# First-layer token statistics computed from the feature-major input, with the token-major load moved later

A Trainium2 kernel in raw Bass, reviewed for correctness before it was run.

## The reference

~~~python
import math
import jax, jax.numpy as jnp
from jax import lax
import numpy as np
D_MODEL = 2048
BATCH = 1
SEQ = 256
DEPTH = 2
HEAD_DIM = 128
N_MIX_HEADS = D_MODEL // HEAD_DIM
A_HEADS = 3 * N_MIX_HEADS // 4
A_WIDTH = A_HEADS * HEAD_DIM
B_GROUPS = N_MIX_HEADS - A_HEADS
B_GROUP_DIM = HEAD_DIM
B_WIDTH = B_GROUPS * B_GROUP_DIM
EVEN_IN_WIDTH = 3 * A_WIDTH + B_WIDTH
DILATED_CONFIGS = ((128, 1), (512, 4), (2048, 16))
C_HEADS = D_MODEL // (2 * HEAD_DIM)
C_QK_WIDTH = C_HEADS * 2 * HEAD_DIM
C_V_DIM = 2 * HEAD_DIM
ODD_IN_WIDTH = 2 * C_QK_WIDTH + C_HEADS * C_V_DIM
D_FF = 4 * D_MODEL
NUM_BUCKETS = 32
MAX_DISTANCE = 1024
BIAS_HEADS = A_HEADS + C_HEADS
Q_BLOCK = 128
NORM_EPS = 1e-6
NEG_INF = -1e30
N_EVEN = (DEPTH + 1) // 2
N_ODD = DEPTH // 2
kernel_name = "hybrid_dilated_fourier_diffattn_encoder"
def rmsnorm(x, g):
    xf = x.astype(jnp.float32)
    y = xf * lax.rsqrt(jnp.mean(xf * xf, axis=-1, keepdims=True) + NORM_EPS)
    return (y * g.astype(jnp.float32)).astype(x.dtype)
def t5_bucket(rel):
    half = NUM_BUCKETS // 2
    base = jnp.where(rel > 0, half, 0)
    n = jnp.abs(rel)
    max_exact = half // 2
    nf = jnp.maximum(n, 1).astype(jnp.float32)
    large = max_exact + (jnp.log(nf / max_exact) / math.log(MAX_DISTANCE / max_exact)
                         * (half - max_exact)).astype(jnp.int32)
    large = jnp.minimum(large, half - 1)
    return base + jnp.where(n < max_exact, n, large)
def dilated_branch(q, k, v, table_a, window, dil):
    B, S, H, Dh = q.shape
    half = window // (2 * dil)
    qb = half
    L = S // dil
    nb = -(-L // qb)
    Lp = nb * qb
    def to_cls(t):
        t = t.reshape(B, L, dil, H, Dh).transpose(0, 2, 1, 3, 4)
        return jnp.pad(t, ((0, 0), (0, 0), (0, Lp - L), (0, 0), (0, 0)))
    def band(t):
        tp = jnp.pad(t, ((0, 0), (0, 0), (qb, qb), (0, 0), (0, 0)))
        tp = tp.reshape(B, dil, nb + 2, qb, H, Dh)
        return jnp.concatenate([tp[:, :, :-2], tp[:, :, 1:-1], tp[:, :, 2:]], axis=3)
    qblk = to_cls(q).reshape(B, dil, nb, qb, H, Dh)
    kband = band(to_cls(k))
    vband = band(to_cls(v)).astype(jnp.float32)
    qi = jnp.arange(qb)
    kj = jnp.arange(3 * qb)
    rel = kj[None, :] - qb - qi[:, None]
    t_key = jnp.arange(nb)[:, None] * qb + kj[None, :] - qb
    key_ok = (t_key >= 0) & (t_key < L)
    mask = (jnp.abs(rel) <= half)[None] & key_ok[:, None, :]
    bias = table_a.astype(jnp.float32)[t5_bucket(rel * dil)].transpose(2, 0, 1)
    logits = jnp.einsum('bcnqhd,bcnkhd->bcnhqk', qblk, kband).astype(jnp.float32)
    logits = logits * (1.0 / math.sqrt(Dh)) + bias[None, None, None]
    logits = jnp.where(mask[None, None, :, None], logits, NEG_INF)
    m = jnp.max(logits, axis=-1, keepdims=True)
    p = jnp.exp(logits - m)
    den = jnp.sum(p, axis=-1)
    o = jnp.einsum('bcnhqk,bcnkhd->bcnqhd', p, vband)
    o = o / den.transpose(0, 1, 2, 4, 3)[..., None]
    lse = (m[..., 0] + jnp.log(den)).transpose(0, 1, 2, 4, 3)
    o = o.reshape(B, dil, Lp, H, Dh)[:, :, :L].transpose(0, 2, 1, 3, 4).reshape(B, S, H, Dh)
    lse = lse.reshape(B, dil, Lp, H)[:, :, :L].transpose(0, 2, 1, 3).reshape(B, S, H)
    return o, lse
def dilated_attention(q, k, v, table_a):
    outs, lses = [], []
    for window, dil in DILATED_CONFIGS:
        o, l = dilated_branch(q, k, v, table_a, window, dil)
        outs.append(o)
        lses.append(l)
    w = jax.nn.softmax(jnp.stack(lses, axis=0), axis=0)
    return jnp.sum(w[..., None] * jnp.stack(outs, axis=0), axis=0)
def fourier_mix(u, w_f):
    B, S, _ = u.shape
    g = u.reshape(B, S, B_GROUPS, B_GROUP_DIM).astype(jnp.float32)
    f = jnp.fft.fft2(g, axes=(1, 3), norm='ortho').real
    return jnp.einsum('bsgc,gce->bsge', f, w_f.astype(jnp.float32)).reshape(B, S, B_WIDTH)
def even_mixer(h, w_in, w_f, w_out, table):
    B, S, _ = h.shape
    proj = h @ w_in
    qa = proj[..., :A_WIDTH].reshape(B, S, A_HEADS, HEAD_DIM)
    ka = proj[..., A_WIDTH:2 * A_WIDTH].reshape(B, S, A_HEADS, HEAD_DIM)
    va = proj[..., 2 * A_WIDTH:3 * A_WIDTH].reshape(B, S, A_HEADS, HEAD_DIM)
    ub = proj[..., 3 * A_WIDTH:]
    oa = dilated_attention(qa, ka, va, table[:, :A_HEADS]).reshape(B, S, A_WIDTH)
    ob = fourier_mix(ub, w_f)
    return jnp.concatenate([oa, ob], axis=-1).astype(h.dtype) @ w_out
def diff_attention(h, w_qkv, w_out, lq1, lk1, lq2, lk2, subln_g, table, layer_idx):
    B, S, _ = h.shape
    lambda_init = 0.8 - 0.6 * math.exp(-0.3 * layer_idx)
    proj = h @ w_qkv
    q = proj[..., :C_QK_WIDTH].reshape(B, S, C_HEADS, 2, HEAD_DIM)
    k = proj[..., C_QK_WIDTH:2 * C_QK_WIDTH].reshape(B, S, C_HEADS, 2, HEAD_DIM)
    v = proj[..., 2 * C_QK_WIDTH:].reshape(B, S, C_HEADS, C_V_DIM).astype(jnp.float32)
    f32 = jnp.float32
    lam = (jnp.exp(jnp.sum(lq1.astype(f32) * lk1.astype(f32)))
           - jnp.exp(jnp.sum(lq2.astype(f32) * lk2.astype(f32))) + lambda_init)
    table_c = table[:, A_HEADS:].astype(f32)
    nqb = S // Q_BLOCK
    qblocks = jnp.moveaxis(q.reshape(B, nqb, Q_BLOCK, C_HEADS, 2, HEAD_DIM), 1, 0)
    kpos = jnp.arange(S)
    scale = 1.0 / math.sqrt(HEAD_DIM)
    def one_block(args):
        qb, i = args
        qpos = i * Q_BLOCK + jnp.arange(Q_BLOCK)
        rel = kpos[None, :] - qpos[:, None]
        bias = table_c[t5_bucket(rel)].transpose(2, 0, 1)
        logits = jnp.einsum('bqhcd,bkhcd->bhcqk', qb, k).astype(f32) * scale
        p = jax.nn.softmax(logits + bias[None, :, None], axis=-1)
        a = p[:, :, 0] - lam * p[:, :, 1]
        return jnp.einsum('bhqk,bkhe->bqhe', a, v)
    o = lax.map(one_block, (qblocks, jnp.arange(nqb)))
    o = jnp.moveaxis(o, 0, 1).reshape(B, S, C_HEADS, C_V_DIM)
    o = rmsnorm(o, subln_g) * (1.0 - lambda_init)
    return o.reshape(B, S, C_HEADS * C_V_DIM).astype(h.dtype) @ w_out
def sqrelu_mlp(h, w1, w2):
    return jnp.square(jax.nn.relu(h @ w1)) @ w2
def setup_inputs(seed: int = 0) -> dict:
    key = jax.random.key(seed)
    ks = jax.random.split(key, 20)
    f32 = jnp.float32
    nrm = lambda k, shape, s: jax.random.normal(k, shape, f32) * s
    return {
        'x': nrm(ks[0], (BATCH, SEQ, D_MODEL), 1.0),
        'norm_mix_g': 1.0 + nrm(ks[1], (DEPTH, D_MODEL), 0.02),
        'norm_ffn_g': 1.0 + nrm(ks[2], (DEPTH, D_MODEL), 0.02),
        'norm_final_g': 1.0 + nrm(ks[3], (D_MODEL,), 0.02),
        'rel_bias_table': nrm(ks[4], (NUM_BUCKETS, BIAS_HEADS), 0.3),
        'w_in_even': nrm(ks[5], (N_EVEN, D_MODEL, EVEN_IN_WIDTH), D_MODEL ** -0.5),
        'w_fnet': nrm(ks[6], (N_EVEN, B_GROUPS, B_GROUP_DIM, B_GROUP_DIM), B_GROUP_DIM ** -0.5),
        'w_out_even': nrm(ks[7], (N_EVEN, D_MODEL, D_MODEL), D_MODEL ** -0.5),
        'w_qkv_odd': nrm(ks[8], (N_ODD, D_MODEL, ODD_IN_WIDTH), D_MODEL ** -0.5),
        'lambda_q1': nrm(ks[9], (N_ODD, HEAD_DIM), 0.1),
        'lambda_k1': nrm(ks[10], (N_ODD, HEAD_DIM), 0.1),
        'lambda_q2': nrm(ks[11], (N_ODD, HEAD_DIM), 0.1),
        'lambda_k2': nrm(ks[12], (N_ODD, HEAD_DIM), 0.1),
        'subln_g': 1.0 + nrm(ks[13], (N_ODD, C_V_DIM), 0.02),
        'w_out_odd': nrm(ks[14], (N_ODD, D_MODEL, D_MODEL), D_MODEL ** -0.5),
        'w_ff1': nrm(ks[15], (DEPTH, D_MODEL, D_FF), D_MODEL ** -0.5),
        'w_ff2': nrm(ks[16], (DEPTH, D_FF, D_MODEL), 0.5 * D_FF ** -0.5),
    }
def reference(x, norm_mix_g, norm_ffn_g, norm_final_g, rel_bias_table, w_in_even, w_fnet,
              w_out_even, w_qkv_odd, lambda_q1, lambda_k1, lambda_q2, lambda_k2, subln_g,
              w_out_odd, w_ff1, w_ff2):
    for i in range(DEPTH):
        h = rmsnorm(x, norm_mix_g[i])
        j = i // 2
        if i % 2 == 0:
            x = x + even_mixer(h, w_in_even[j], w_fnet[j], w_out_even[j], rel_bias_table)
        else:
            x = x + diff_attention(h, w_qkv_odd[j], w_out_odd[j], lambda_q1[j], lambda_k1[j],
                                   lambda_q2[j], lambda_k2[j], subln_g[j], rel_bias_table, i)
        x = x + sqrelu_mlp(rmsnorm(x, norm_ffn_g[i]), w_ff1[i], w_ff2[i])
    return rmsnorm(x, norm_final_g)
_drawn_inputs = setup_inputs
def setup_inputs(seed=0):
    import zlib
    import numpy as np
    out = dict(_drawn_inputs(seed))
    spreads = {}
    factors = {'norm_mix_g': 3.287,
     'norm_ffn_g': 3.589,
     'norm_final_g': 8.68,
     'lambda_q1': 3.092,
     'subln_g': 35.814,
     'lambda_q2': 3.531}
    for name, (base, spread) in spreads.items():
        noise = np.random.default_rng([zlib.crc32(name.encode()), seed]).standard_normal(out[name].shape)
        drawn = base * np.exp(spread * noise) if base else spread * noise
        out[name] = __import__('jax').numpy.asarray(drawn.astype(out[name].dtype))
    for name, factor in factors.items():
        out[name] = (out[name] * factor).astype(out[name].dtype)
    return out
~~~

## The kernel before

This version passed the check below.

Parts that the change does not touch are left out, as marked.

~~~python
from contextlib import ExitStack
import math
import numpy as np
import concourse.bass as bass
from concourse import mybir
F32 = mybir.dt.float32
F32R = mybir.dt.float32r
ALU = mybir.AluOpType
ACT = mybir.ActivationFunctionType
AX_X = mybir.AxisListType.X
P = 128
D = 2048
SEQ = 256
KT = D // P
QT = SEQ // P
A_HEADS, GROUPS, C_HEADS = 12, 4, 8
HEADS = A_HEADS + C_HEADS
BUCKETS = 32
FF_CHUNKS = 4
EPS = 1e-6
SCALE = 1.0 / math.sqrt(P)
LAMBDA_INIT = 0.8 - 0.6 * math.exp(-0.3 * 1)
LINE = 2 * SEQ
HALF = KT // 2 * P
RAW_SLOTS = 4
RING = 4
WIDE = 4 * P
COL_GROUPS = D // WIDE
OPEN = 4
N0 = 2 * OPEN
OPEN_RING = RING * HALF // WIDE
CHUNKS = ((0, 1), (1, 2), (2, 3), (3, 4), (4, 5), (5, 6), (6, 8), (8, 10), (10, 12), (12, 14), (14, 16))
CHUNK_OF = {lo: c for c, (lo, hi) in enumerate(CHUNKS)}
WARM = 10
# ... lines 35 to 45 left out
UNITS = U_FF1 + 2 * KT * FF_CHUNKS
# ... lines 47 to 64 left out
G_LAST = G_FF1 + COL_GROUPS * (FF_CHUNKS - 1)
# ... lines 66 to 71 left out
SQUARES = QT * COL_GROUPS
BIAS_FIRST = 4
Y_DVE = ((0, D // 2, D), (1, 6 * P, 11 * P), (1, 11 * P, D))
Y_ACT = ((0, 0, D // 2), (1, 0, 6 * P))
def trunk(nc, first_x, x_fm, x_tok, opening, weights, final_gain, subln, lambdas, positions, w_fnet,
          channel_dft, position_dft, identity, out):
    ctx = ExitStack()
    with ctx:
        def sb(name, shape, dt=F32):
            return ctx.enter_context(nc.sbuf_tensor(name, shape, dt))
        def pb(name, shape):
            return ctx.enter_context(nc.psum_tensor(name, shape, F32))
        def sem(name):
            return ctx.enter_context(nc.semaphore(name))
# ... lines 86 to 110 left out
        lam_diff = sb("lam_diff", [P, 1])
        neg_lam = sb("neg_lam", [P, 1])
        pos_dft = sb("pos_dft", [P, QT, 2, SEQ])
        ch_map = sb("ch_map", [P, GROUPS, 2, P])
        mixed = sb("mixed", [P, QT, 2 * P])
        ident = sb("ident", [P, P])
        ones = sb("ones", [P, P])
        minus_half = sb("minus_half", [P, 2])
        first_act = sb("first_act", [P, 1])
        copied = sb("copied", [P, SEQ])
        summed = head[:, 4 * KT:]
        relu = sb("relu", [P, SEQ])
        square = sb("square", [P, SEQ])
        proj_full = relu
        squares_out = mixed[:].rearrange("p t c -> p (t c)")
        first_squares_out = mid[:, 0:2, :].rearrange("p k c -> p (k c)")
        rstd = sb("rstd", [P, SEQ])
        token_parts = sb("token_parts", [P, QT, COL_GROUPS + 1])
        mean_sq = sb("mean_sq", [P, QT])
        rstd_col = sb("rstd_col", [P, QT])
        q_t = sb("q_t", [P, 2, SEQ], F32R)
        k_t = sb("k_t", [P, 2, SEQ], F32R)
        logits = sb("logits", [P, 2, QT, SEQ])
        probs = logits
        wf = logits[:, 1, :, :].rearrange("p t (g e) -> p (t g) e", e=P)
        ch_dft = logits[:, 0, :, 0:P]
        u_all = pos_dft[:, 1, :, :].rearrange("p t c -> p (t c)")
        u_t, u_middle = u_all[:, 0:SEQ], u_all[:, SEQ + 1:SEQ + 1 + P]
        u_fold = logits[:, 1, 1, :].rearrange("p (r t) -> p r t", r=2)
        mixed_fold = mixed[:, 0, :].rearrange("p (r e) -> p r e", r=2)
        row_max = sb("row_max", [P, 2, QT])
# ... lines 142 to 166 left out
        bias_line = nc.dram_tensor("bias_line", (HEADS, LINE), F32, kind="Internal").ap()
        raw_landed = [sem(f"raw_landed{i}") for i in range(RAW_SLOTS)]
        open_landed = [sem(f"open_landed{c}") for c in range(len(CHUNKS))]
        x_landed = [sem(f"x_landed{c}") for c in range(len(CHUNKS))]
        tokens_landed = [sem(f"tokens_landed{t}") for t in range(QT)]
        open_hi, open_lo, open_used = sem("open_hi"), sem("open_lo"), sem("open_used")
        hi_ready, lo_ready = sem("hi_ready"), sem("lo_ready")
        w_used = sem("w_used")
        acc_free = sem("acc_free")
        copy_ready = sem("copy_ready")
        scaled = sem("scaled")
        squared = sem("squared")
        mid_hi, mid_ready = sem("mid_hi"), sem("mid_ready")
        gx_hi, gx_ready = sem("gx_hi"), sem("gx_ready")
        first_rows_done, last_rows_done = sem("first_rows_done"), sem("last_rows_done")
        x_done, turned = sem("x_done"), sem("turned")
        sq_done = sem("sq_done")
        mean_ready, inv_ready = sem("mean_ready"), sem("inv_ready")
        bcast_ready, rstd_ready = sem("bcast_ready"), sem("rstd_ready")
        v_first_done, v_hi_ready, v_split = sem("v_first_done"), sem("v_hi_ready"), sem("v_split")
        scores_ready, scores_read = sem("scores_ready"), sem("scores_read")
        max_done, neg_ready, exp_done = sem("max_done"), sem("neg_ready"), sem("exp_done")
        soft_steps, attn_ready = sem("soft_steps"), sem("attn_ready")
        qk_hi, qk_ready = sem("qk_hi"), sem("qk_ready")
        pt_ready, pt_copied, pt_split = sem("pt_ready"), sem("pt_copied"), sem("pt_split")
        o_ready = sem("o_ready")
        osq_done, omean_ready = sem("osq_done"), sem("omean_ready")
        oinv_ready, onorm_ready, ot_ready = sem("oinv_ready"), sem("onorm_ready"), sem("ot_ready")
        u_steps, u_folded = sem("u_steps"), sem("u_folded")
        mix1_ready, mix_copied, mix2_ready = sem("mix1_ready"), sem("mix_copied"), sem("mix2_ready")
        small_landed, tab_landed, dft_landed = sem("small_landed"), sem("tab_landed"), sem("dft_landed")
        pos_landed = sem("pos_landed")
# ... lines 199 to 218 left out
        block = ctx.enter_context(nc.Block())
        @block.sync
        def _(sp):
            def load(u, o=0):
                slot = u % RAW_SLOTS
                if u < OPEN + RAW_SLOTS and isinstance(o, int):
                    sp.wait_ge(open_lo, RAW_SLOTS * (slot + 1))
                else:
                    sp.wait_ge(lo_ready, 2 * (u - RAW_SLOTS + 1) - N0 + 2 * o)
                sp.dma_start(raw[:, slot, :], weights[u - OPEN + o]).then_inc(raw_landed[slot], 16)
            for c, (lo, hi) in enumerate(CHUNKS):
                if c != 1:
                    sp.dma_start(raw_open[:, lo:hi, :], opening[:, lo:hi, :]).then_inc(open_landed[c], 16)
                if c:
                    sp.dma_start(x_first[:, lo:hi, :], x_fm[:, lo:hi, :]).then_inc(x_landed[c], 16)
            for t in range(QT):
                load(OPEN + t)
                sp.dma_start(x[:, t, :], x_tok[:, t, :]).then_inc(tokens_landed[t], 16)
            load(6)
            sp.wait_ge(line_stored, 16)
            load_bias(sp, bias_first, 0, 0, BIAS_FIRST)
            for u in range(7, OPEN + 2 * RAW_SLOTS):
                load(u)
            load_bias(sp, bias_rest, BIAS_FIRST, BIAS_FIRST, A_HEADS)
            with sp.Fori(2, UNITS // RAW_SLOTS - 1) as i:
                for s in range(RAW_SLOTS):
                    load(RAW_SLOTS + s, RAW_SLOTS * i)
            for i, rows in enumerate(Y_DVE):
                sp.wait_ge(y_ready, i + 1)
                store_rows(sp, *rows)
            sp.wait_ge(y_stored, 16 * len(Y_DVE + Y_ACT))
        @block.gpsimd
        def _(pool):
            pool.memset(ones[:], 1.0)
            pool.memset(token_parts[:, :, 2:COL_GROUPS], 0.0)
            pool.memset(token_parts[:, :, COL_GROUPS:], EPS)
            pool.memset(minus_half[:], -0.5).then_inc(ones_ready, 1)
            pool.wait_ge(open_lo, KT // 2)
            pool.dma_start(ident[:], identity).then_inc(small_landed, 16)
            pool.dma_start(lam_in[:], lambdas).then_inc(small_landed, 16)
            pool.dma_start(sub_gain_in[:], subln).then_inc(small_landed, 16)
            pool.wait_ge(open_lo, KT)
            for t in range(QT):
                pool.wait_ge(tokens_landed[t], 16)
            pool.dma_start(wf[:], w_fnet.rearrange("g c e -> c g e")).then_inc(dft_landed, 16)
            pool.dma_start(ch_dft, channel_dft).then_inc(dft_landed, 16)
            pool.dma_start(pos_dft[:, 0, :, :], position_dft).then_inc(pos_landed, 16)
            pool.wait_ge(ones_ready, 1)
            def token_inverse(n):
                pool.wait_ge(mean_ready, n + 1)
                pool.tensor_tensor(rstd_col[:], mean_sq[:], minus_half[:], ALU.pow).then_inc(inv_ready, 1)
            token_inverse(N_MIX0)
            token_inverse(N_FFN0)
            token_inverse(N_MIX1)
            with pool.Fori(0, C_HEADS) as h:
                pool.wait_ge(omean_ready, h + 1)
                pool.tensor_tensor(o_inv[:], o_mean[:], minus_half[:], ALU.pow).then_inc(oinv_ready, 1)
            pool.wait_ge(o_ready, HEADS)
            pool.dma_start(gain_row, bass.AP(final_gain.tensor, 0, [[0, P], [1, D]])).then_inc(gain_row_landed, 16)
            token_inverse(N_FFN1)
            for t in range(QT):
                pool.wait_ge(mean_ready, N_FINAL + t + 1)
                pool.tensor_tensor(rstd_col[:, t:t + 1], mean_sq[:, t:t + 1], minus_half[:, t:t + 1], ALU.pow
                                   ).then_inc(inv_ready, 1)
        @block.scalar
        def _(act):
# ... lines 285 to 298 left out
            def narrow(u, w, o=0, ow=0, before=(), first=(), second=()):
# ... lines 300 to 306 left out
                for step in second:
                    step()
            def quarter(u, o=0, before=(), first=(), second=(), split=True):
                for step in before:
                    step()
# ... lines 312 to 319 left out
            def hi_gx(n, k, source):
                act.activation(gx[:, k, 0:SEQ], source, ACT.Copy, scale=gain[:, n, bass.ts(k, 1)]).then_inc(gx_hi, 1)
            def square_tokens(count, t, g):
                if count:
                    act.wait_ge(sq_done, count)
                act.activation(squares_out, x[:, t, columns(g)], ACT.Square, scale=1.0 / math.sqrt(D), accum_out=token_parts[:, t, g:g + 1]
                               ).then_inc(sq_done, 1)
            def squares(n, group, g):
                def step():
# ... lines 329 to 338 left out
            def values_hi(layer, group, count):
                def step():
                    act.wait_ge(inv_ready, (N_MIX0, N_MIX1)[layer] + 1)
                    for t in range(QT):
                        if t == 0:
# ... lines 344 to 348 left out
                        act.activation(v_of(group)[:, 0, t, :], v_banks[layer][t], ACT.Copy,
                                       scale=rstd_col[:, t:t + 1]).then_inc(v_hi_ready, 1)
                return step
            def exps(m, s, heads_before):
                def step():
                    act.wait_ge(neg_ready, s + 1)
                    act.wait_ge(attn_ready, QT * heads_before)
                    for t in range(QT):
                        act.activation(probs[:, m, t, :], logits[:, m, t, :], ACT.Exp, bias=neg_max[:, m, t:t + 1],
                                       accum_out=row_sum[:, m, t:t + 1]).then_inc(exp_done, 1)
                return step
            def copy_attn(n):
# ... lines 361 to 376 left out
            for k in range(KT):
                if k in CHUNK_OF and k:
                    act.wait_ge(x_landed[CHUNK_OF[k]], 16)
                if k == 0:
                    open_hi_part(k)
                    act.wait_ge(x_landed[0], 16)
                    hi_gx(N_MIX0, k, summed)
                else:
                    hi_gx(N_MIX0, k, x_first[:, k, :])
                    open_hi_part(k)
                if k == 3:
                    act.wait_ge(line_ready, 1)
                    act.activation(line, scores_flat[0][0:HEADS, :], ACT.Copy).then_inc(line_copied, 1)
                    act.wait_ge(line_copied, 1)
                    act.dma_start(bias_line, line).then_inc(line_stored, 16)
            def first_squares(t):
                act.wait_ge(tokens_landed[t], 16)
                for g in range(2):
                    if t or g:
                        act.wait_ge(sq_done, COL_GROUPS // 2 * (2 * t + g))
                    act.activation(first_squares_out, x[:, t, g * D // 2:(g + 1) * D // 2], ACT.Square,
                                   scale=1.0 / math.sqrt(D), accum_out=token_parts[:, t, g:g + 1]
                                   ).then_inc(sq_done, COL_GROUPS // 2)
            split_hi(8)
            split_hi(9)
            first_squares(0)
            split_hi(10)
            split_hi(11)
            first_squares(1)
            def copy_maps():
                act.wait_ge(map_ready, 1)
                act.activation(ch_map[:, :, 0, :], ps_o[:].rearrange("p (g e) -> p g e", g=GROUPS), ACT.Copy)
                act.activation(ch_map[:, :, 1, :], attn_flat.rearrange("p (g e) -> p g e", g=GROUPS), ACT.Copy
                               ).then_inc(map_copied, 1)
            def exp_lambdas():
                act.wait_ge(lam_sum_ready, 1)
                act.activation(lam_exp[:], ps_aux[:, 0:2], ACT.Exp).then_inc(lam_exp_ready, 1)
            def hi_att0(h):
                def step():
                    act.wait_ge(o_ready, h + 1)
                    act.activation(mid[:, h, 0:SEQ], ps_o[:, 0:SEQ], ACT.Copy).then_inc(mid_hi, 1)
                return step
            def copy_mixed(g):
                def step():
# ... lines 421 to 424 left out
            def hi_mix(g):
                def step():
                    act.wait_ge(mix2_ready, g + 1)
                    act.activation(mid[:, A_HEADS + g, 0:SEQ], ps_aux[:, 0:SEQ], ACT.Copy).then_inc(mid_hi, 1)
                return step
            for h in range(A_HEADS):
# ... lines 431 to 465 left out
            def hidden(u, w, m, f, k, o=0, ow=0, om=0, of=0):
                def hi_hidden():
                    act.wait_ge(squared, k + 1 + om)
                    act.activation(mid[:, f + of, 0:SEQ], square[:], ACT.Copy).then_inc(mid_hi, 1)
                narrow(u, w, o, ow, second=[hi_hidden])
            def group(u, G, g, m, w, o=0, oG=0, om=0):
                for q in range(4):
                    quarter(u + q, o)
# ... lines 474 to 477 left out
            def o_squares(h):
                def step():
# ... lines 480 to 482 left out
                    else:
                        act.wait_ge(sq_done, SQUARES * (N_MIX1 + 1))
                    for t in range(QT):
                        act.activation(o_sq[:, t, :], ps_o[:, t * SEQ:(t + 1) * SEQ], ACT.Square,
                                       accum_out=o_sum[:, t:t + 1]).then_inc(osq_done, 1)
                return step
            def hi_att1(h):
                def step():
                    act.wait_ge(ot_ready, h + 1)
                    for j in range(2):
                        act.activation(mid[:, 2 * h + j, 0:SEQ], attn_flat[:, j * SEQ:(j + 1) * SEQ], ACT.Copy,
                                       scale=sub_gain[:, j:j + 1]).then_inc(mid_hi, 1)
                return step
            for q in range(4):
# ... lines 497 to 543 left out
        def _(dve):
# ... lines 545 to 549 left out
            def narrow(u, w, evac, o=0, before=(), first=(), second=()):
# ... lines 551 to 557 left out
                for step in second:
                    step()
            def quarter(u, o=0, before=(), first=(), second=(), split=True):
                for step in before:
                    step()
# ... lines 563 to 570 left out
            def sum_product(w, ow=0):
                dve.wait_ge(copy_ready, w + 1 + ow)
                if w:
                    dve.wait_ge(scaled, w + ow)
                dve.tensor_tensor(summed, acc[w % 2][:, 0:SEQ], copied[:], ALU.add).then_inc(acc_free, 1)
                dve.wait_ge(acc_free, w + 1 + ow)
            def heads_part(w, dst, n, scale=1.0):
                def step():
                    sum_product(w)
# ... lines 580 to 589 left out
            def fourier_part(w, g):
                def step():
# ... lines 592 to 596 left out
                    dve.wait_ge(u_steps, 2)
                    dve.tensor_tensor(u_fold[:, 0, :], u_all[:, 0:P], u_all[:, SEQ:P:-1], ALU.add).then_inc(u_folded, 1)
                    dve.tensor_tensor(u_fold[:, 1, 1:], u_all[:, 1:P], u_all[:, SEQ - 1:P:-1], ALU.subtract
                                      ).then_inc(u_folded, 1)
# ... lines 601 to 604 left out
                dve.scalar_tensor_tensor(gx[:, k, SEQ:], source, gain[:, n, bass.ts(k, 1)],
                                         gx[:, k, 0:SEQ].bitcast(F32), ALU.mult, ALU.subtract).then_inc(gx_ready, 1)
            def turned_lo(n, g):
                def step():
                    for j in range(WIDE // P):
                        k = WIDE // P * g + j
                        lo_gx(n, k, turned_tile(j), k + 1 - j % 2)
                return step
            def add_group(u_last, G, g, banks, o=0, oG=0):
                def step():
                    for t in range(QT):
                        if t == 0:
                            dve.wait_ge(first_rows_done, G + 1 + oG)
                        else:
                            dve.wait_ge(w_used, 2 * u_last + 2 - N0 + 2 * o)
                        dve.tensor_tensor(x[:, t, columns(g)], x[:, t, columns(g)], banks[g][t], ALU.add
                                          ).then_inc(x_done, 1)
                return step
            def token_stats(n):
                def step():
                    dve.wait_ge(sq_done, SQUARES * (n + 1))
                    dve.tensor_reduce(mean_sq[:], token_parts[:], AX_X, ALU.add).then_inc(mean_ready, 1)
                return step
            def token_rstd(n):
                def step():
                    dve.wait_ge(bcast_ready, n + 1)
                    dve.tensor_copy(rstd[:], spread_bank[n][:, 0:SEQ]).then_inc(rstd_ready, 1)
                    dve.wait_ge(rstd_ready, n + 1)
                return step
            def values_lo(layer, group, count):
                def step():
# ... lines 636 to 659 left out
                                      ALU.subtract).then_inc(pt_split, 1)
                return step
            def open_lo_part(k):
                dve.wait_ge(open_hi, k + 1)
                dve.tensor_tensor(lo_open[:, k % OPEN_RING, :], raw_open[:, k, :],
                                  hi_open[:, k % OPEN_RING, :].bitcast(F32), ALU.subtract).then_inc(open_lo, 1)
            open_lo_part(0)
            lo_gx(N_MIX0, 0, summed, 0)
            for k in range(1, KT):
                lo_gx(N_MIX0, k, x_first[:, k, :], k)
                open_lo_part(k)
            dve.wait_ge(ones_ready, 1)
            dve.wait_ge(small_landed, 16 * 3)
            dve.tensor_tensor(lam_prod[:], lam_in[:, 0:4:2], lam_in[:, 1:4:2], ALU.mult).then_inc(lam_steps, 1)
            dve.tensor_scalar(sub_gain[:], sub_gain_in[:], 1.0 - LAMBDA_INIT, None, ALU.mult).then_inc(lam_steps, 1)
            split_lo(8)
            split_lo(9)
            split_lo(10)
            split_lo(11)
            token_stats(N_MIX0)()
            def negative_lambda():
                dve.wait_ge(lam_exp_ready, 1)
                dve.tensor_tensor(lam_diff[:], lam_exp[:, 1:2], lam_exp[:, 0:1], ALU.subtract).then_inc(lam_steps, 1)
                dve.wait_ge(lam_steps, 3)
                dve.tensor_scalar(neg_lam[:], lam_diff[:], -LAMBDA_INIT, None, ALU.add).then_inc(lam_steps, 1)
            def normalise(h):
                def step():
                    dve.wait_ge(exp_done, QT * (h + 1))
                    if h:
                        dve.wait_ge(attn_ready, QT * h)
                    dve.reciprocal(row_inv[:, 0, :], row_sum[:, 0, :]).then_inc(soft_steps, 1)
                    dve.wait_ge(soft_steps, h + 1)
                    if h:
                        dve.wait_ge(pt_ready, h)
                    for t in range(QT):
                        dve.tensor_scalar(attn[:, t, :], probs[:, 0, t, :], row_inv[:, 0, t:t + 1], None, ALU.mult
                                          ).then_inc(attn_ready, 1)
                return step
# ... lines 698 to 754 left out
            def hidden(u, w, m, f, k, o=0, ow=0, om=0, of=0):
# ... lines 756 to 766 left out
                narrow(u, w, evac, o, first=[] if n is None else [token_rstd(n)], second=[lo_hidden])
            def group(u, G, g, m, w, o=0, oG=0, om=0):
                for q in range(4):
                    quarter(u + q, o, first=[add_group(u + 3, G, g, chunk_banks, o, oG)] if q == 3 else [])
# ... lines 771 to 774 left out
            def combine(h):
                def step():
# ... lines 777 to 788 left out
                    for t in range(QT):
                        dve.scalar_tensor_tensor(attn[:, t, :], probs[:, 1, t, :], lam_inv[:, t:t + 1],
                                                 part0[:, t, :], ALU.mult, ALU.add).then_inc(attn_ready, 1)
                return step
            def head_norm(h):
# ... lines 794 to 870 left out
            for t in range(QT):
# ... lines 872 to 874 left out
                gained(t, last)
                dve.wait_ge(sq_done, SQUARES * N_FINAL + QT * last + t + 1)
                dve.tensor_reduce(mean_sq[:, t:t + 1], token_parts[:, t:t + 1, :], AX_X, ALU.add
                                  ).then_inc(mean_ready, 1)
                dve.wait_ge(inv_ready, N_FINAL + t + 1)
                dve.wait_ge(y_gained, QT * last + t + 1)
# ... lines 881 to 885 left out
        def _(pe):
            def narrow_half(n, w, kts, o=0, hooks=None, tile_count=None):
                hooks = hooks or {}
                pe.wait_ge(lo_ready, n + 1 - N0 + 2 * o)
                for j, kt in enumerate(kts):
# ... lines 891 to 896 left out
                    if j % 2:
                        for i in (j - 1, j):
                            ins = pe.matmul(acc[w % 2][:, SEQ:], w_lo[:, n % RING, i * P:(i + 1) * P],
                                            gx[:, kts[i], 0:SEQ], start=False, stop=kts[i] == KT - 1)
                ins.then_inc(w_used, 1)
                for step in hooks.get(KT // 2, ()):
                    step()
            FIRST, SECOND = range(0, KT // 2), range(KT // 2, KT)
            def narrow(u, w, o=0, ow=0, hooks=({}, {}), tile_count=None):
                if w > 1:
                    pe.wait_ge(acc_free, w - 1 + ow)
                narrow_half(2 * u, w, FIRST, o, hooks[0], tile_count)
                narrow_half(2 * u + 1, w, SECOND, o, hooks[1], tile_count)
            def wide_half(n, part, q, operand, banks, o=0, free=(), between=(), done=None, order=range(KT)):
                pe.wait_ge(lo_ready, n + 1 - N0 + 2 * o)
                for t in range(QT):
# ... lines 913 to 924 left out
                    if t == 0 and done is not None:
                        ins.then_inc(done, 1)
                ins.then_inc(w_used, 1)
            def quarter(u, q, operand, banks, done, o=0, free=(), tiles=None, middle=(), late=(), after=(),
                        order=range(KT)):
                for part in range(2):
# ... lines 931 to 937 left out
            def added(count):
                def step():
                    pe.wait_ge(x_done, count)
                return step
            def values_quarter(layer, group, count, u, q, **hooks):
                def split(t):
                    def step():
# ... lines 945 to 948 left out
            def spread(n):
                def step():
                    pe.wait_ge(inv_ready, n + 1)
                    for t in range(QT):
                        ins = pe.matmul(spread_bank[n][:, t * P:(t + 1) * P],
                                        rstd_col[:, t:t + 1].to_broadcast([P, P]), ident[:], start=True, stop=True)
                    ins.then_inc(bcast_ready, 1)
                return step
            def turn_group(n, group, g):
                def step():
# ... lines 959 to 961 left out
                    for j in range(WIDE // P):
                        cols = slice((WIDE // P * g + j) * P, (WIDE // P * g + j + 1) * P)
                        for t in range(QT):
                            ins = pe.transpose(turned_tile(j)[:, t * P:(t + 1) * P], x[:, t, cols], ident[:])
                    ins.then_inc(turned, 1)
                return step
            def split_matmul(out, lhsT, rhs, start, stop):
# ... lines 969 to 971 left out
            def scores(m, qk, read):
                def step():
# ... lines 974 to 976 left out
                    for t in range(QT):
                        ins = split_matmul(ps_scores[m][:, t, :], lambda a: q_t[:, a, t * P:(t + 1) * P],
                                           lambda b: k_t[:, b, :], True, True)
                    ins.then_inc(scores_ready, 1)
                return step
            def turn_attn(n):
                def step():
# ... lines 984 to 990 left out
                    for kt in range(QT):
                        for t in range(QT):
                            ins = pe.transpose(ps_attn_t[:, kt, t * P:(t + 1) * P], attn[:, t, kt * P:(kt + 1) * P],
                                               ident[:])
                    ins.then_inc(pt_ready, 1)
                return step
            def attend0(h):
                def step():
# ... lines 999 to 1004 left out
                    for kt in range(QT):
                        ins = split_matmul(ps_o[:, 0:SEQ], lambda a: v[:, a, kt, part * P:(part + 1) * P],
                                           lambda b: attn_t[:, b, kt, :], kt == 0, kt == QT - 1)
                    ins.then_inc(o_ready, 1)
                return step
            def mix_channels(g):
                def step():
# ... lines 1012 to 1016 left out
                    pe.matmul(scores_flat[1][:, 0:P], u_fold[:, 0, :], ch_map[:, g, 0, :], start=True, stop=True)
                    pe.matmul(scores_flat[1][:, P:2 * P], u_fold[:, 1, :], ch_map[:, g, 1, :], start=True, stop=False)
                    pe.matmul(scores_flat[1][:, P:2 * P], u_middle, ch_map[:, g, 0, :], start=False,
                              stop=True).then_inc(mix1_ready, 1)
                return step
            def mix_positions(g):
                def step():
                    pe.wait_ge(mix_copied, g + 1)
                    if g:
                        pe.wait_ge(mid_ready, MADE0[A_HEADS + g - 1] + 1)
                    else:
                        pe.wait_ge(pos_landed, 16)
                    for r in range(2):
                        ins = pe.matmul(ps_aux[:, 0:SEQ], mixed_fold[:, r, :], pos_dft[:, 0, r, :], start=r == 0,
                                        stop=r == 1)
                    ins.then_inc(mix2_ready, 1)
                return step
            def bias_rows():
                pe.wait_ge(tab_landed, 16)
                pe.matmul(scores_flat[0][0:HEADS, :], tab, one_hot, start=True, stop=True).then_inc(line_ready, 1)
            def group_maps():
                pe.wait_ge(dft_landed, 16 * 2)
                for r, bank in enumerate((ps_o[:], attn_flat)):
                    ins = pe.matmul(bank, ch_dft[:, r, :], wf.rearrange("p g e -> p (g e)"), start=True, stop=True)
                ins.then_inc(map_ready, 1)
            def lambda_sums():
                pe.wait_ge(lam_steps, 1)
                pe.wait_ge(rstd_ready, N_MIX0 + 1)
                pe.matmul(ps_aux[:, 0:2], ones[:], lam_prod[:], start=True, stop=True).then_inc(lam_sum_ready, 1)
            pe.wait_ge(ones_ready, 1)
            for _ in range(WARM):
                pe.matmul(ps_aux[:, 0:P], ones[:], ones[:], start=True, stop=True)
            for kt in range(KT):
                w, w_rest = hi_open[:, kt % OPEN_RING, :], lo_open[:, kt % OPEN_RING, :]
# ... lines 1051 to 1054 left out
                    pe.matmul(v_banks[0][t], hi[t], w, start=kt == 0, stop=False)
                pe.wait_ge(open_lo, kt + 1)
                pe.wait_ge(gx_ready, kt + 1)
                for t in range(QT):
                    pe.matmul(v_banks[0][t], hi[t], w_rest, start=False, stop=False)
                    ins = pe.matmul(v_banks[0][t], lo[t], w, start=False, stop=kt == KT - 1)
                    if t == 0 and kt == KT - 1:
                        ins.then_inc(v_first_done, 1)
                ins.then_inc(open_used, 1)
                if kt == 1:
                    bias_rows()
            pe.wait_ge(small_landed, 16 * 3)
            for h in range(A_HEADS):
                u, w, g = head0_unit(h), head0_narrow(h), h - MIX_HEAD0
                if h == 0:
                    narrow(u, w)
                    narrow(u + 1, w + 1, hooks=({4: [spread(N_MIX0)]}, {4: [group_maps]}))
                    pe.wait_ge(line_copied, 1)
                elif g > 0:
                    narrow(u, w, hooks=({}, {4: [mix_channels(g - 1), turn_attn(h - 1)], 8: [mix_positions(g - 1)]}))
                    narrow(u + 1, w + 1, hooks=({}, {4: [attend0(h - 1)]}))
                else:
                    narrow(u, w, hooks=({}, {4: [turn_attn(h - 1)]}))
                    narrow(u + 1, w + 1, hooks=({}, {4: [attend0(h - 1)]}))
                if g >= 0:
                    narrow(u + 2, w + 2, hooks=({8: [scores(0, 2 * h + 2, h)]}, {}))
                else:
                    group = h // V_HEADS0 + 1
                    values_quarter(0, group, group, u + 2, h % V_HEADS0,
                                   middle=[scores(0, 2 * h + 2, h)] + ([lambda_sums] if h == 0 else []))
            none = dict()
            def wide_stage(u0, g0, n, banks, free, m, hooks=(none,) * 4, order=range(KT)):
                for g in range(COL_GROUPS):
                    for q in range(4):
# ... lines 1089 to 1111 left out
            def hidden(u, w, m, f, k, o=0, ow=0, om=0, of=0):
# ... lines 1113 to 1118 left out
                narrow(u, w, hooks=({4: [turn_group(n, group - 1, COL_GROUPS - 1)]}, {4: [spread(n)]}),
                       tile_count=KT * n)
            def group(u, G, g, m, w, o=0, oG=0, om=0):
                def banks_free():
                    pe.wait_ge(x_done, QT * (G - 1) + QT * oG)
                    if g == 1:
                        pe.wait_ge(acc_free, w + om)
# ... lines 1126 to 1136 left out
            def attend1(h):
                def step():
# ... lines 1139 to 1142 left out
                    for t in range(QT):
                        for kt in range(QT):
                            ins = split_matmul(ps_o[:, t * SEQ:(t + 1) * SEQ],
                                               lambda a: attn_t[:, a, kt, t * P:(t + 1) * P],
                                               lambda b: v[:, b, kt, part * 2 * P:(part + 1) * 2 * P],
                                               kt == 0, kt == QT - 1)
                    ins.then_inc(o_ready, 1)
                return step
            def turn_output(h):
                def step():
                    pe.wait_ge(onorm_ready, QT * (h + 1))
                    for j in range(2):
                        for t in range(QT):
                            ins = pe.transpose(attn_flat[:, j * SEQ + t * P:j * SEQ + (t + 1) * P],
                                               o_norm[:, t, j * P:(j + 1) * P], ident[:])
                    ins.then_inc(ot_ready, 1)
                return step
            def scores1(m, h):
                return scores(m, 2 * A_HEADS + 4 * h + 2 * m + 2, A_HEADS + 2 * h)
            def values1(group, u, q, **hooks):
                if q == 3:
                    pe.wait_ge(gx_ready, KT * N_MIX1 + KT)
# ... lines 1165 to 1206 left out
            for t in range(QT):
                bank, done = ffn_banks[COL_GROUPS - 1][t], (first_rows_done, last_rows_done)[t]
                for part in range(RING):
# ... lines 1210 to 1212 left out
                    for i in range(2):
# ... lines 1214 to 1217 left out
                        ins = pe.matmul(bank, lo, w_hi[:, n % RING, cols], start=False, stop=tile == KT - 1)
                ins.then_inc(done, 1)
def feed_forward(eng, layer, hidden, group):
    u0, w0, g0 = (U_FF0, U_FF1)[layer], (W_FF0, W_FF1)[layer], (G_FF0, G_FF1)[layer]
# ... lines 1222 to 1291 left out
def kernel(x, norm_mix_g, norm_ffn_g, norm_final_g, rel_bias_table, w_in_even, w_fnet, w_out_even, w_qkv_odd,
# ... lines 1293 to 1315 left out
    aps = {name: nc.dram_tensor(f"{name}_dram", a.shape, mybir.dt.from_np(a.dtype), kind="ExternalInput").ap()
           for name, a in arrays.items()}
    out = nc.dram_tensor("out_dram", (SEQ, D), F32, kind="ExternalOutput").ap()
# ... lines 1319 to 1322 left out
~~~

## The change

The first RMS norm's mean squares no longer need the token-major copy of the input. ScalarE squares the feature-major tiles already resident in `x_first` into the still-unused `x` buffer, VectorE folds the blocks to one `[P, SEQ]` tile, and TensorE sums over partitions with a ones column. The token-major load of `x` is then deferred until the scratch use ends, which frees DMA time in the opening for weights and the Fourier constants. The first residual adds wait for that load.

~~~diff
--- before.py
+++ after.py
@@ -122,9 +122,9 @@
         relu = sb("relu", [P, SEQ])
         square = sb("square", [P, SEQ])
         proj_full = relu
         squares_out = mixed[:].rearrange("p t c -> p (t c)")
-        first_squares_out = mid[:, 0:2, :].rearrange("p k c -> p (k c)")
+        x_squares = x[:].rearrange("p t (b c) -> p (t b) c", b=2)
         rstd = sb("rstd", [P, SEQ])
         token_parts = sb("token_parts", [P, QT, COL_GROUPS + 1])
         mean_sq = sb("mean_sq", [P, QT])
         rstd_col = sb("rstd_col", [P, QT])
@@ -179,8 +179,9 @@
         mid_hi, mid_ready = sem("mid_hi"), sem("mid_ready")
         gx_hi, gx_ready = sem("gx_hi"), sem("gx_ready")
         first_rows_done, last_rows_done = sem("first_rows_done"), sem("last_rows_done")
         x_done, turned = sem("x_done"), sem("turned")
+        x_folded, sums_ready = sem("x_folded"), sem("sums_ready")
         sq_done = sem("sq_done")
         mean_ready, inv_ready = sem("mean_ready"), sem("inv_ready")
         bcast_ready, rstd_ready = sem("bcast_ready"), sem("rstd_ready")
         v_first_done, v_hi_ready, v_split = sem("v_first_done"), sem("v_hi_ready"), sem("v_split")
@@ -230,17 +231,19 @@
                 if c != 1:
                     sp.dma_start(raw_open[:, lo:hi, :], opening[:, lo:hi, :]).then_inc(open_landed[c], 16)
                 if c:
                     sp.dma_start(x_first[:, lo:hi, :], x_fm[:, lo:hi, :]).then_inc(x_landed[c], 16)
-            for t in range(QT):
-                load(OPEN + t)
-                sp.dma_start(x[:, t, :], x_tok[:, t, :]).then_inc(tokens_landed[t], 16)
-            load(6)
+            for u in range(OPEN, 7):
+                load(u)
             sp.wait_ge(line_stored, 16)
             load_bias(sp, bias_first, 0, 0, BIAS_FIRST)
             for u in range(7, OPEN + 2 * RAW_SLOTS):
                 load(u)
+            sp.wait_ge(sq_done, SQUARES)
             load_bias(sp, bias_rest, BIAS_FIRST, BIAS_FIRST, A_HEADS)
+            sp.wait_ge(sums_ready, 1)
+            for t in range(QT):
+                sp.dma_start(x[:, t, :], x_tok[:, t, :]).then_inc(tokens_landed[t], 16)
             with sp.Fori(2, UNITS // RAW_SLOTS - 1) as i:
                 for s in range(RAW_SLOTS):
                     load(RAW_SLOTS + s, RAW_SLOTS * i)
             for i, rows in enumerate(Y_DVE):
@@ -249,18 +252,15 @@
             sp.wait_ge(y_stored, 16 * len(Y_DVE + Y_ACT))
         @block.gpsimd
         def _(pool):
             pool.memset(ones[:], 1.0)
-            pool.memset(token_parts[:, :, 2:COL_GROUPS], 0.0)
             pool.memset(token_parts[:, :, COL_GROUPS:], EPS)
             pool.memset(minus_half[:], -0.5).then_inc(ones_ready, 1)
             pool.wait_ge(open_lo, KT // 2)
             pool.dma_start(ident[:], identity).then_inc(small_landed, 16)
             pool.dma_start(lam_in[:], lambdas).then_inc(small_landed, 16)
             pool.dma_start(sub_gain_in[:], subln).then_inc(small_landed, 16)
             pool.wait_ge(open_lo, KT)
-            for t in range(QT):
-                pool.wait_ge(tokens_landed[t], 16)
             pool.dma_start(wf[:], w_fnet.rearrange("g c e -> c g e")).then_inc(dft_landed, 16)
             pool.dma_start(ch_dft, channel_dft).then_inc(dft_landed, 16)
             pool.dma_start(pos_dft[:, 0, :, :], position_dft).then_inc(pos_landed, 16)
             pool.wait_ge(ones_ready, 1)
@@ -388,22 +388,19 @@
                     act.wait_ge(line_ready, 1)
                     act.activation(line, scores_flat[0][0:HEADS, :], ACT.Copy).then_inc(line_copied, 1)
                     act.wait_ge(line_copied, 1)
                     act.dma_start(bias_line, line).then_inc(line_stored, 16)
-            def first_squares(t):
-                act.wait_ge(tokens_landed[t], 16)
-                for g in range(2):
-                    if t or g:
-                        act.wait_ge(sq_done, COL_GROUPS // 2 * (2 * t + g))
-                    act.activation(first_squares_out, x[:, t, g * D // 2:(g + 1) * D // 2], ACT.Square,
-                                   scale=1.0 / math.sqrt(D), accum_out=token_parts[:, t, g:g + 1]
-                                   ).then_inc(sq_done, COL_GROUPS // 2)
+            def feature_squares(b):
+                act.activation(x_squares[:, b, :], x_first[:, 4 * b:4 * b + 4, :].rearrange("p k c -> p (k c)"),
+                               ACT.Square, scale=1.0 / math.sqrt(D)).then_inc(sq_done, QT)
+            feature_squares(0)
             split_hi(8)
+            feature_squares(1)
             split_hi(9)
-            first_squares(0)
+            feature_squares(2)
+            feature_squares(3)
             split_hi(10)
             split_hi(11)
-            first_squares(1)
             def copy_maps():
                 act.wait_ge(map_ready, 1)
                 act.activation(ch_map[:, :, 0, :], ps_o[:].rearrange("p (g e) -> p g e", g=GROUPS), ACT.Copy)
                 act.activation(ch_map[:, :, 1, :], attn_flat.rearrange("p (g e) -> p g e", g=GROUPS), ACT.Copy
@@ -616,8 +613,10 @@
                         if t == 0:
                             dve.wait_ge(first_rows_done, G + 1 + oG)
                         else:
                             dve.wait_ge(w_used, 2 * u_last + 2 - N0 + 2 * o)
+                        if isinstance(oG, int) and G + oG < COL_GROUPS:
+                            dve.wait_ge(tokens_landed[t], 16)
                         dve.tensor_tensor(x[:, t, columns(g)], x[:, t, columns(g)], banks[g][t], ALU.add
                                           ).then_inc(x_done, 1)
                 return step
             def token_stats(n):
@@ -671,13 +670,23 @@
             dve.wait_ge(ones_ready, 1)
             dve.wait_ge(small_landed, 16 * 3)
             dve.tensor_tensor(lam_prod[:], lam_in[:, 0:4:2], lam_in[:, 1:4:2], ALU.mult).then_inc(lam_steps, 1)
             dve.tensor_scalar(sub_gain[:], sub_gain_in[:], 1.0 - LAMBDA_INIT, None, ALU.mult).then_inc(lam_steps, 1)
+            def fold_squares(b, blocks, cols):
+                dve.wait_ge(*blocks)
+                dve.tensor_tensor(x_squares[:, 0, 0:cols], x_squares[:, 0, 0:cols], b, ALU.add).then_inc(x_folded, 1)
             split_lo(8)
+            fold_squares(x_squares[:, 1, :], (sq_done, QT * 2), 4 * SEQ)
             split_lo(9)
+            for b in range(2, KT // 4):
+                dve.wait_ge(sq_done, QT * (b + 1))
+                fold_squares(x_squares[:, b, :], (x_folded, b - 1), 4 * SEQ)
+            fold_squares(x_squares[:, 0, 2 * SEQ:4 * SEQ], (x_folded, 3), 2 * SEQ)
+            fold_squares(x_squares[:, 0, SEQ:2 * SEQ], (x_folded, 4), SEQ)
             split_lo(10)
+            dve.wait_ge(sums_ready, 1)
+            dve.tensor_scalar(mean_sq[:], ps_aux[:, SEQ:SEQ + QT], EPS, None, ALU.add).then_inc(mean_ready, 1)
             split_lo(11)
-            token_stats(N_MIX0)()
             def negative_lambda():
                 dve.wait_ge(lam_exp_ready, 1)
                 dve.tensor_tensor(lam_diff[:], lam_exp[:, 1:2], lam_exp[:, 0:1], ALU.subtract).then_inc(lam_steps, 1)
                 dve.wait_ge(lam_steps, 3)
@@ -1030,8 +1039,14 @@
                         ins = pe.matmul(ps_aux[:, 0:SEQ], mixed_fold[:, r, :], pos_dft[:, 0, r, :], start=r == 0,
                                         stop=r == 1)
                     ins.then_inc(mix2_ready, 1)
                 return step
+            def token_sums():
+                pe.wait_ge(x_folded, 5)
+                for t in range(QT):
+                    ins = pe.matmul(ps_aux[:, SEQ + t:SEQ + t + 1], x_squares[:, 0, t * P:(t + 1) * P], ones[:, 0:1],
+                                    start=True, stop=True)
+                ins.then_inc(sums_ready, 1)
             def bias_rows():
                 pe.wait_ge(tab_landed, 16)
                 pe.matmul(scores_flat[0][0:HEADS, :], tab, one_hot, start=True, stop=True).then_inc(line_ready, 1)
             def group_maps():
@@ -1066,9 +1081,9 @@
             pe.wait_ge(small_landed, 16 * 3)
             for h in range(A_HEADS):
                 u, w, g = head0_unit(h), head0_narrow(h), h - MIX_HEAD0
                 if h == 0:
-                    narrow(u, w)
+                    narrow(u, w, hooks=({}, {4: [token_sums]}))
                     narrow(u + 1, w + 1, hooks=({4: [spread(N_MIX0)]}, {4: [group_maps]}))
                     pe.wait_ge(line_copied, 1)
                 elif g > 0:
                     narrow(u, w, hooks=({}, {4: [mix_channels(g - 1), turn_attn(h - 1)], 8: [mix_positions(g - 1)]}))
~~~

## The check

The check is the build for the chip, then a run in the instruction-level simulator with its race detector on. The run must end, and the outputs must be finite and agree with the reference within bounds. The ways it can end:

A. it passes
B. a data race: two accesses to the same memory (SBUF, PSUM or DRAM) that nothing orders, a PSUM bank conflict among them
C. a semaphore race: a wait that different increments can meet, or an increment or clear that is not ordered with a wait and can change what the wait sees
D. deadlock or hang: instructions wait on each other for ever, whether the build finds the cycle, the simulator stops, or the run times out
E. NaN or inf turns up in an output or on the way
F. wrong values: finite, but they differ from the reference by more than the check allows
G. a read of memory that was never written or still holds another tile's data, or an access out of bounds
H. the build refuses the kernel: no space, an operand or instruction that the hardware rules do not allow, or a check of the builder such as low-precision accumulation
I. the chip stops the program with an error

## The review, before the run

**Sources of the squares (least trusted).** `feature_squares(b)` reads `x_first[:, 4 * b:4 * b + 4, :]` for b = 0..3, so all sixteen tiles, tile 0 included.

- The only visible loads of `x_first` are in the chunk loop, under `if c:`. `CHUNKS[0]` is `(0, 1)`, so tile 0 is skipped and chunks 1 to 10 write tiles 1..15.
- Feature tile 0 arrives elsewhere. ScalarE waits on `x_landed[0]` and calls `hi_gx(N_MIX0, k, summed)`, and VectorE calls `lo_gx(N_MIX0, 0, summed, 0)`. `summed` is `head[:, 4 * KT:]`.
- Every other k uses `x_first[:, k, :]`. The old code therefore never needed tile 0 of `x_first`, and the change adds no load or copy for it.

A separate name for k = 0 makes it unlikely that `summed` and `x_first[:, 0, :]` are the same bytes. `summed` is only `SEQ` wide, as its use as the output of `sum_product` shows. The new `sp.wait_ge(sq_done, SQUARES)` before `load_bias(sp, bias_rest, ...)` suggests that `x_first` lies over `bias_rest`. Eight heads × 512 columns equals 16 × 256, so the sizes fit, and tile 0's part of that space would hold nothing before the bias arrives.

**Consequence.** Columns 0..255 of `x_squares[:, 0, :]` would be squares of never-written memory, which is NaN in the simulator.

- The folds add tiles 4, 8 and 12, then the rest, into exactly those 256 columns.
- `token_sums` then contracts all 128 partitions, so every token's sum is NaN.
- `mean_sq`, `rstd_col`, the `spread` result and the values all follow. Only a load of tile 0 hidden in the omitted lines would save it, and the old version had no reader for one.

**Folds.** `sq_done` rises by QT = 2 per block: 2, 4, 6, 8. The first fold waits for 4, and the loop waits for 6 and 8. `x_folded` is waited at 1, 2, 3, 4 between folds, and PE waits for 5. The widths 1024, 1024, 1024, 512, 256 match their operands. Safe.

**Reuse of `x`.** The token DMA waits `sums_ready`. That follows PE's read, which follows `x_folded` 5, which follows `sq_done` 8. `add_group` waits `tokens_landed[t]` for the first `COL_GROUPS` groups, and later readers are ordered by `x_done`. Safe.

**`bias_rest` over `x_first`.** The load waits for `sq_done` 8, when all ScalarE reads are finished. Safe.

**PSUM.** `token_sums` writes columns `SEQ` and `SEQ + 1` of `ps_aux`. The Trainium skill's page "PSUM — Partial Sum Buffer" says a starting matmul clears written bits over the bank and leaves data alone, so the second matmul does not lose the first result. VectorE reads after `sums_ready`. `spread(N_MIX0)` writes only after `inv_ready`, which follows `mean_ready`. The `ps_aux` declaration is hidden; its `0:SEQ` slices suggest a full bank.

**Deadlock.** Half n = 9 needs `lo_ready` 2, so `split_lo(8)` and `split_lo(9)`. VectorE then finishes the folds and `split_lo(10)` before waiting on `sums_ready`, and PE needs only the folds at that hook. Load 11 needs `lo_ready` 8, which the head loop reaches without the token load. No cycle was found.

**Statistics counts.** `sq_done` still totals `SQUARES` = 8 before the next norm, and `mean_ready` still gets one increment. Dropping the zero memset of `token_parts` is fine provided later norms write all four group columns, as `square_tokens` does by `g`.

**Numerics.** The scale `1/sqrt(D)` inside Square gives x²/D, and EPS is added once. The algebra is right if all inputs exist.

**Pool.** Removing its token waits loses no visible ordering, because `open_lo` at `KT` already covers the opening.

The remaining doubt is whether the failure is reported as the NaN itself or as an uninitialised read. A NaN-filled memory points to the former.

Chances: A 0.11, B 0.04, C 0.01, D 0.03, E 0.53, F 0.05, G 0.20, H 0.02, I 0.01.

Forecast: E

## The result

The version read memory that it had not written, or went out of bounds.

~~~text
RuntimeError: Attempt to read data for sbuf tensor bias (id: 12) accessed memory that's partially uninitialized
~~~

## The repair

A later version passed the same check. Against the failing version:

~~~diff
--- before.py
+++ after.py
@@ -384,20 +384,25 @@
                 else:
                     hi_gx(N_MIX0, k, x_first[:, k, :])
                     open_hi_part(k)
                 if k == 3:
                     act.wait_ge(line_ready, 1)
                     act.activation(line, scores_flat[0][0:HEADS, :], ACT.Copy).then_inc(line_copied, 1)
                     act.wait_ge(line_copied, 1)
                     act.dma_start(bias_line, line).then_inc(line_stored, 16)
             def feature_squares(b):
-                act.activation(x_squares[:, b, :], x_first[:, 4 * b:4 * b + 4, :].rearrange("p k c -> p (k c)"),
-                               ACT.Square, scale=1.0 / math.sqrt(D)).then_inc(sq_done, QT)
+                if b == 0:
+                    act.activation(x_squares[:, 0, 0:SEQ], summed, ACT.Square, scale=1.0 / math.sqrt(D)
+                                   ).then_inc(sq_done, 1)
+                k = max(4 * b, 1)
+                act.activation(x_squares[:, b, (k - 4 * b) * SEQ:],
+                               x_first[:, k:4 * b + 4, :].rearrange("p k c -> p (k c)"),
+                               ACT.Square, scale=1.0 / math.sqrt(D)).then_inc(sq_done, QT if b else 1)
             feature_squares(0)
             split_hi(8)
             feature_squares(1)
             split_hi(9)
             feature_squares(2)
             feature_squares(3)
             split_hi(10)
             split_hi(11)
             def copy_maps():
~~~

## Why

**The fault.** `feature_squares(b)` squares `x_first[:, 4 * b:4 * b + 4, :]`. For b = 0 that is tiles 0 to 3, and no printed line writes tile 0.

- The load loop issues `sp.dma_start(x_first[:, lo:hi, :], x_fm[:, lo:hi, :])` only under `if c:`. `CHUNKS[0]` is `(0, 1)`, so the loop skips tile 0. Chunks 1 to 10 fill tiles 1 to 15.
- The first feature tile lives elsewhere. For k = 0, ScalarE waits on `x_landed[0]` and calls `hi_gx(N_MIX0, k, summed)`, and VectorE calls `lo_gx(N_MIX0, 0, summed, 0)`. `summed` is `head[:, 4 * KT:]`. Both engines read `x_first[:, k, :]` only for k from 1.

The old version printed no reader of tile 0, so the empty slot did no harm. The change added the first one.

**How the message arises.** The call `feature_squares(0)` reads 4 × 256 = 1024 columns per partition. The last 768 were loaded as tiles 1 to 3, and the first 256 were not. That fits "partially uninitialized".

The message names the tensor `bias`, not `x_first`. The declaration of `x_first` is in lines left out. The message and the repair together indicate that it is a view over the storage of `bias`. This also fits the added `sp.wait_ge(sq_done, SQUARES)` before `load_bias(sp, bias_rest, ...)`, which holds the second bias load until the squares are done.

**What the repair does.** For b = 0 it adds an activation from `summed` into `x_squares[:, 0, 0:SEQ]`, which takes the first feature tile from where it really is. It then sets `k = max(4 * b, 1)`. The block-0 read of `x_first` becomes tiles 1 to 3, written from column `(1 - 0) * SEQ` = 256 on. Blocks 1 to 3 keep their old ranges.

This cures the fault. The unwritten bytes are no longer read, and the missing squares enter the sum from the right source. A memset of tile 0 would have removed the unwritten read but dropped 128 of the 2048 features from each mean square.

The change to the increments, `QT if b else 1`, only keeps the counts. Block 0 now gives 1 + 1 = 2, so `sq_done` still reaches 2, 4, 6, 8. The first fold's wait for `QT * 2` = 4 still covers blocks 0 and 1, both activations of block 0 included. No printed line calls `sum_product` on VectorE before the folds; its head loop, where `sum_product` overwrites `summed`, is in lines left out that come later. The new read is therefore ordered before that write.

Nothing else changed between the failing version and the passing one. The folds, `token_sums`, the late token load, its waits and the removed memset all stand in the version that passed.

**Not settled.** The printed message gives no instruction. That it was the block-0 read follows from the chunk loop and from the repair, which alters only that block's source. The exact layout of `x_first` within `bias` is not printed.

## On a chip

It would do harm: block 0 would square whatever those bytes of SBUF held, and `token_sums` would add the result over all 128 partitions into each token's `mean_sq`, so the first norm's scale would be wrong or not finite. This rests on the data flow in the code; what a chip would hold there is not shown.

## The review in hindsight

The review named the cause and chose another letter. The deciding step was sound: it set "`CHUNKS[0]` is `(0, 1)`, so tile 0 is skipped" against the new read of tiles 0 to 3, and saw from `summed` that the first tile lives elsewhere. Its guess that `x_first` shares storage with the bias agrees with the tensor named in the message.

The slip came at the end: "The remaining doubt is whether the failure is reported as the NaN itself or as an uninitialised read. A NaN-filled memory points to the former." It followed the values on to `mean_sq` and beyond, and assumed that the check first speaks where the NaN turns up. The earliest event in its own chain was the activation's read of unwritten columns. That read is the fault itself, and the NaN only its effect, so the order of events favoured G as the first failure. It gave G 0.20.

## What to carry to other kernels

When a change gives a resident buffer a new reader, compare the range it reads with the range that the loads really write, index 0 and other special-cased ends included. A loop that treats its first trip apart, such as `if c:` with another source for k = 0, is a sign that the first slot may be empty. When a read covers bytes never written, the tool can stop at that read, as it did here, before any NaN reaches a result. Repair it by reading the data from where it is, check that the new read is ordered after that data lands and before it is overwritten, and keep the semaphore totals that the waits count on unchanged.
